# A change to a kernel

A Trainium2 kernel in raw Bass. Each change is traced through the code before it is run; then its result is given, and at the end why.

## The inputs

From the reference program:

~~~python
D_MODEL = 1024
BATCH = 1
SEQ = 512
DEPTH = 2
CHUNK = 64
HEAD_DIM = 64
ROPE_THETA = 10000.0
RMS_EPS = 1e-6
A_Q_HEADS = 8
A_KV_HEADS = 2
A_WINDOW = 128
A_WINDOW_CHUNKS = A_WINDOW // CHUNK
B_HEADS = 4
B_LEFT_CHUNKS = 8
REL_CLIP = 128
C_HEADS = 4
C_BLOCK = 128
D_FF = 2816
CONV_WIDTH = 3
A_Q = A_Q_HEADS * HEAD_DIM
A_KV = A_KV_HEADS * HEAD_DIM
B_HD = B_HEADS * HEAD_DIM
C_HD = C_HEADS * HEAD_DIM
IN_SPLITS = [A_Q, A_KV, A_KV, B_HD, B_HD, B_HD, C_HD, C_HD, C_HD, C_HEADS]
N_IN = sum(IN_SPLITS)
N_BRANCH = 3
kernel_name = "hybrid_gated_swa_chunkrel_fox_convglu"
_drawn_inputs = setup_inputs
def setup_inputs(seed: int = 0) -> dict:
    key = jax.random.key(seed)
    ks = jax.random.split(key, 20)
    f32 = jnp.float32
    def nrm(k, shape, scale):
        return jax.random.normal(k, shape, f32) * scale
    L = DEPTH
    return {
        "x": nrm(ks[0], (BATCH, SEQ, D_MODEL), 1.0),
        "norm1_g": 1.0 + nrm(ks[1], (L, D_MODEL), 0.02),
        "w_in": nrm(ks[2], (L, D_MODEL, N_IN), D_MODEL ** -0.5),
        "b_f": 3.0 + nrm(ks[3], (L, C_HEADS), 0.5),
        "sinks": nrm(ks[4], (L, A_Q_HEADS), 0.5),
        "rel_bias": nrm(ks[5], (L, B_HEADS, 2 * REL_CLIP + 1), 0.1),
        "w_gate": nrm(ks[6], (L, D_MODEL, N_BRANCH * D_MODEL), D_MODEL ** -0.5),
        "b_gate": nrm(ks[7], (L, N_BRANCH * D_MODEL), 0.02),
        "w_br_a": nrm(ks[8], (L, A_Q, D_MODEL), A_Q ** -0.5),
        "w_br_b": nrm(ks[9], (L, B_HD, D_MODEL), B_HD ** -0.5),
        "w_br_c": nrm(ks[10], (L, C_HD, D_MODEL), C_HD ** -0.5),
        "w_out": nrm(ks[11], (L, D_MODEL, D_MODEL), D_MODEL ** -0.5),
        "norm2_g": 1.0 + nrm(ks[12], (L, D_MODEL), 0.02),
        "w_up": nrm(ks[13], (L, D_MODEL, 2 * D_FF), D_MODEL ** -0.5),
        "conv_w": nrm(ks[14], (L, CONV_WIDTH, 2 * D_FF), CONV_WIDTH ** -0.5),
        "conv_b": nrm(ks[15], (L, 2 * D_FF), 0.02),
        "w_down": nrm(ks[16], (L, D_FF, D_MODEL), D_FF ** -0.5),
        "final_g": 1.0 + nrm(ks[17], (D_MODEL,), 0.02),
    }
def setup_inputs(seed=0):
    import zlib
    import numpy as np
    out = dict(_drawn_inputs(seed))
    spreads = {}
    factors = {'norm1_g': 5.404,
     'sinks': 8.0,
     'rel_bias': 6.722,
     'b_gate': 8.0,
     'norm2_g': 2.786,
     'final_g': 2.873}
    for name, (base, spread) in spreads.items():
        noise = np.random.default_rng([zlib.crc32(name.encode()), seed]).standard_normal(out[name].shape)
        drawn = base * np.exp(spread * noise) if base else spread * noise
        out[name] = __import__('jax').numpy.asarray(drawn.astype(out[name].dtype))
    for name, factor in factors.items():
        out[name] = (out[name] * factor).astype(out[name].dtype)
    return out
~~~

## The kernel

This version passes the check below. Parts that the changes do not touch are left out, as marked.

~~~python
from contextlib import ExitStack
import concourse.bass as bass
import numpy as np
from concourse import mybir
F32 = mybir.dt.float32
F32R = mybir.dt.float32r
ACT = mybir.ActivationFunctionType
ALU = mybir.AluOpType
P = 128
L = 2
S = 512
D = 1024
C = D // P
T = S // P
HD = 64
Q_SCALE = HD ** -0.5
# ... lines 17 to 22 left out
HALVES = (12, 10)
# ... lines 24 to 31 left out
WIN = [("win", i) for i in range(18)]
GATES = [u for b in range(3) for p in range(C // 2)
         for u in (("gate", b, 2 * p), ("gate", b, 2 * p + 1), ("proj", b, p))]
WOUT = [("wout", m) for m in range(C)]
MIX = WIN + GATES + WOUT
NMIX = len(MIX)
NUP = 2 * FF
NDOWN = 2 * 2 * C
UNITS = NMIX + NUP + NDOWN
PROJ_K = (A_PAIRS, B_PAIRS, C_PAIRS)
PROJ_K0 = (0, A_PAIRS, A_PAIRS + B_PAIRS)
Q_WIN = {0: 0, 1: 1, 2: 2, 3: 3, 6: 4, 7: 5, 12: 6, 13: 7}
K_WIN = {4: 0, 8: 1, 9: 2, 14: 3, 15: 4}
V_WIN = {5: 0, 10: 1, 11: 2, 16: 3, 17: 4}
ROPE = [0, 1, 2, 3, 4]
V_AT = {7: 0, 12: 1, 13: 2, 18: 3, 19: 4}
AUG_AT = 15
REL_AT = 14
F_AT = (3, 2)
MEAN_AT = (1, 0)
CHUNK = 64
CHUNKS = S // CHUNK
A_STEPS = [(g, c) for g in range(A_PAIRS // 2) for c in range(CHUNKS)]
NA = len(A_STEPS)
STEPS = A_STEPS + [(p, t, s) for p in range(A_PAIRS, PAIRS) for t in range(T) for s in range(2)]
NSTEP = len(STEPS)
# ... lines 58 to 64 stand in the diff
QK_UNIT = 6
BURSTS = [4 * b + 3 for b in range(NA // 4)] + [NA + 8 * b + 7 for b in range(B_PAIRS + C_PAIRS)]
def steps_per_unit():
    last_a = NA + PV
    done = [0 if u < 6 else min(last_a, round(last_a * (u - 6) / 13)) for u in range(20)]
    done += [last_a + min(NSTEP - NA, round((NSTEP - NA) * (u - 19) / 24)) for u in range(20, NMIX)]
    first = [0] + done[:-1]
    return [b - a for a, b in zip(first, done)], first
N_STEPS, STEP0 = steps_per_unit()
def groups_of_mixer():
    ahead, inside, g = {}, {}, 0
    for u, unit in enumerate(MIX):
        ahead[u] = []
        if V_AT.get(u, 0) > 0:
            ahead[u].append(("v", V_AT[u], g))
            g += 1
        if u == AUG_AT:
            ahead[u] += [("aug", 0, g), ("aug", 1, g + 1)]
            g += 2
        n = 2 if unit[0] == "proj" else 1
        inside[u] = list(range(g, g + n))
        g += n
    return ahead, inside, g
AHEAD, INSIDE, GMIX = groups_of_mixer()
NBANK = 4
assert GMIX % NBANK == 0 and NMIX % SPL == 0 and NUP % RAW == 0 and NDOWN % RAW == 0
def const_array():
# ... lines 92 to 98 left out
    spread1 = np.zeros((P, 2))
    for f in range(4):
        for part in range(2):
            spread1[32 * f + 2 + part, 0] = spread1[32 * f + part, 1] = 1.0
    parts["spread1"] = spread1
    parts["own_rows"] = np.arange(P)[:, None] // 32 == np.arange(4)[None, :]
    parts["own_half"] = np.arange(P)[:, None] // HD == np.arange(2)[None, :]
    parts["eps"] = np.full((P, 1), EPS)
    return np.concatenate([parts[n] for n in CONST_AT], 1).astype(np.float32)
CONST_AT, CONST_COLS = {}, 0
for _name, _n in (("ident", P), ("mean", P), ("mask_b", P), ("mask_c", S),
                  ("spread1", 2), ("own_rows", 4), ("own_half", 2), ("eps", 1)):
    CONST_AT[_name] = (CONST_COLS, _n)
    CONST_COLS += _n
def spread_array():
    spread = np.zeros((4, 2, 2, P), np.float32)
    for f in range(4):
        for part in range(2):
            spread[f, 0, part, 32 * f + part] = 1.0
            spread[f, 1, part, 32 * f + 2 + part] = -1.0
    return spread.reshape(4, 4 * P)
def rotary_table():
    inv = np.float32(10000.0) ** (-np.arange(0, HD, 2, dtype=np.float32) / np.float32(HD))
    ang = np.arange(S, dtype=np.float32)[None, :] * inv.astype(np.float32)[:, None]
    rows = np.tile(ang, (P // (HD // 2), 1)).astype(np.float64)
    return np.stack([np.cos(rows), np.sin(rows)], 1).astype(np.float32)
def qk_items(i):
    p, j = i // 8 + 1, i % 8
    return SPLIT_QK[p][j:j + 1] if p < GROUPS else []
def width(step):
    return 2 * P if step < NA else (STEPS[step][1] + 1) * P
def window(c):
    return max(0, c - 1) * CHUNK
def turned_at(step):
    if step < NA:
        return STEPS[step][1] * P
    return sum(width(i) for i in range(NA + (step - NA) // 8 * 8 + step % 2, step, 2))
TURNED = max(turned_at(i) + width(i) for i in range(NSTEP))
def unit_cols(u):
    return PROJ_K[u[1]] * 2 * P if u[0] == "proj" else SLOT
def raw_slot(n):
    return n % RAW if n < NMIX else (n - NMIX) % RAW
RAW_PER_LAYER = [sum(1 for n in range(UNITS) if raw_slot(n) == s) for s in range(RAW)]
RAW_AT_FFN = [sum(1 for n in range(NMIX) if raw_slot(n) == s) for s in range(RAW)]
class Signal:
    def __init__(self, sem, per_layer, head=0):
        self.sem, self.per_layer, self.head = sem, per_layer, head
    def at(self, layer, n):
        return layer * self.per_layer + (n + 1 + self.head)
def build(nc, A):
    with ExitStack() as ctx:
        def sb(name, shape, dt=F32):
            return ctx.enter_context(nc.sbuf_tensor(name, shape, dt))
        def ps(name):
            return ctx.enter_context(nc.psum_tensor(name, [P, S], F32))
        def sem(name):
            return ctx.enter_context(nc.semaphore(name))
        def signal(name, per_layer, head=0):
# ... lines 157 to 159 left out
        act2 = sb("act2", [P, HALVES[0], 2, S], F32R)
# ... lines 161 to 182 left out
        spread1, own_rows, own_half, eps = const("spread1"), const("own_rows"), const("own_half"), const("eps")
# ... lines 184 to 187 left out
        wf = sb("wf", [P, C, 4])
        wf_st = sb("wf_st", [P, C, 36], F32R)
        wf_hi, wf_lo = wf_st[:, :, 0:4], wf_st[:, :, 32:36]
        stat = sb("stat", [P, 2, T])
        mx = sb("mx", [P, 8])
        nmx = sb("nmx", [P, 8])
        sums = sb("sums", [P, 8])
        sink_e = sb("sink_e", [P, 8])
        rsum = sb("rsum", [P, 8])
        nsink = sb("nsink", [P, 4])
        hi_f = hg[:, 0].bitcast(F32)
        x_in = q[:, :, :].rearrange("p c s -> p (c s)").rearrange("p (t d) -> p t d", t=T)
        out_st = x_in
        spread_in = v[0:4, 0].rearrange("p t d -> p (t d)")
        sq = [probT[:, i, 0:S] for i in range(2)]
        ssum = prob[2]
        f_lin, f_aux, f_min, f_cum = prob[0], prob[1], prob[2], probT[:, 0, 0:S]
        y_sum = [[prob[t][:, :] for t in range(T)], [rel[:, t, :] for t in range(T)]]
        y_gained = [out_st[:, t, 0:S] for t in range(T)]
        gain_row, junk = tab[:, :, :].rearrange("p i s -> p (i s)"), tmp[0][:, :]
        rot, vt = tmp, tmp[1]
        q_st = [act2[:, p] for p in range(PAIRS)]
        f_part = [act2[0:4, PAIRS - 1, i, :] for i in range(2)]
        acc = [q[:, m, :] for m in range(6)] + [k[:, 0, :], v[:, 0].rearrange("p t d -> p (t d)")]
        MERGED_AT = [0, 1, 2, 3, 4, 5, 8, 9]
# ... lines 213 to 222 stand in the diff
        def k_st(kc, s):
            return act2[:, PAIRS + 2 * (kc % 2) + s]
        HP = S + 2
        pads = q[:, :, :].rearrange("p c s -> p (c s)")[:, 0:4 * HP].rearrange("p (i s) -> p i s", i=4)
        hpad = [[pads[:, 2 * i + j, :] for j in range(2)] for i in range(2)]
        cv = [[k[:, 2 * i + j, :] for j in range(2)] for i in range(2)]
        th = [v[:, j].rearrange("p t d -> p (t d)") for j in range(2)]
        bank = [ps(f"dense{i}") for i in range(NBANK)]
        bank_s = [ps("scores0"), ps("scores1")]
        bank_t = ps("turned")
        bank_y = ps("branch")
        bank_r = [bank_s[0], bank_s[1], bank_t, bank_y]
        raw_in = [sem(f"raw_in{i}") for i in range(RAW)]
        warm = sem("warm")
        late_in = sem("late_in")
        half_in = sem("half_in")
        half_hi = sem("half_hi")
        half_lo = sem("half_lo")
        gains_in = sem("gains_in")
        const_in = sem("const_in")
        x_in_s = [sem(f"x_in{i}") for i in range(C // 2)]
        tab_in = sem("tab_in")
        small_in = sem("small_in")
        wf_in = sem("wf_in")
        relrow_in = sem("relrow_in")
# ... lines 248 to 269 left out
        qk_hi = signal("qk_hi", QK_AT[GROUPS])
        qk_lo = signal("qk_lo", QK_AT[GROUPS])
# ... lines 272 to 283 left out
        scores = signal("scores", NSTEP, 1)
# ... lines 285 to 345 left out
        for n_, u_ in enumerate(MIX):
            for kind_, c_, g_ in AHEAD[n_]:
                freed[g_] = ({"v": v_done, "aug": aug}[kind_], c_)
            for i_, g_ in enumerate(INSIDE[n_]):
                if u_[0] == "win":
                    freed[g_] = (rope_cos, u_[1]) if u_[1] in ROPE else (qkv, u_[1])
                elif u_[0] == "gate":
                    freed[g_] = (gate_x, u_[1] * C + u_[2])
                elif u_[0] == "proj":
# ... lines 355 to 362 left out
        def down_order(half):
            u = 0
            for m4 in range(0, C, 4):
                for part in range(2):
                    for m in range(m4, m4 + 4):
                        yield u, m, part
                        u += 1
        @block.sync
        def _(sp):
# ... lines 372 to 402 left out
            def load_down(l, half):
                cols = HALVES[half] // 2 * P
                for u, m, part in down_order(half):
# ... lines 406 to 408 left out
                    sp.dma_start(raw[:, s, 0:cols], A[f"w_down{half}"][l, 2 * m + part]).then_inc(raw_in[s], 16)
            def load_layer_head(l):
                sp.wait_ge(scores.sem, scores.at(l, -1))
# ... lines 412 to 459 left out
        def _(pe):
            mm = nc.tensor.matmul
            pe.sem_inc(used.sem, used.head)
            pe.sem_inc(turned.sem, turned.head)
            pe.sem_inc(pv.sem, pv.head)
            pe.sem_inc(scores.sem, scores.head)
            pe.sem_inc(v_turn.sem, v_turn.head)
            def split_mm(out, col, s, xhi, xlo, start, stop, m=P):
                a, b = whi[:, s, col:col + m], wlo[:, s, col:col + m]
                mm(out, a, xhi, start=start, stop=False)
                mm(out, a, xlo, start=False, stop=False)
                return mm(out, b, xhi, start=False, stop=stop)
            def bank_free(l, g):
                if g < NBANK:
                    pe.wait_ge(h_new.sem, h_new.at(l, g - NBANK))
                else:
                    sig, e = freed[g - NBANK]
                    pe.wait_ge(sig.sem, sig.at(l, e))
            def mean_squares(l, e):
                pe.wait_ge(ssum_done.sem, ssum_done.at(l, e * C - 1))
                mm(bank_t[:, :], mean, ssum[:, :], start=True, stop=True).then_inc(ms.sem, 1)
            def scores_free(l, i):
                if 0 <= i - 2 < NA:
                    pe.wait_ge(s_exp.sem, s_exp.at(l, i - 2))
                else:
                    pe.wait_ge(s_max.sem, s_max.at(l, i - 2))
            def step_scores_a(l, i):
                g, c = STEPS[i]
# ... lines 488 to 500 stand in the diff
                p, t, s = STEPS[i]
                w = width(i)
                scores_free(l, i)
                kc = p - 3
                k0 = 0
                forget = p >= A_PAIRS + B_PAIRS
                if s == 0 and t == 0:
                    pe.wait_ge(qk_lo.sem, qk_lo.at(l, QK_AT[p - 1] - 1))
                    if forget:
                        pe.wait_ge(aug.sem, aug.at(l, 1))
                b = bank_s[i % 2]
                n = w
                a, kk = q_st[p][:, s, t * P:(t + 1) * P], k_st(kc, s)
                mm(b[:, 0:n], a, kk[:, 0, k0:k0 + n], start=True, stop=False)
                last = mm(b[:, 0:n], a, kk[:, 1, k0:k0 + n], start=False, stop=not forget)
                if forget:
                    f = 2 * (p - A_PAIRS - B_PAIRS) + s
                    last = mm(b[:, 0:n], fq[:, f, t * P:(t + 1) * P], fk[:, 0:n], start=False, stop=True)
                last.then_inc(scores.sem, 1)
            def step_turn(l, i):
                pe.wait_ge(s_norm.sem, s_norm.at(l, i))
                pe.wait_ge(p_t.sem, p_t.at(l, i - 1))
                if i == 0:
                    pe.wait_ge(v_done.sem, v_done.at(l, 0))
                for j in range(width(i) // P):
# ... lines 526 to 528 left out
            def chunks_pv(l, b):
# ... lines 530 to 532 left out
                for c in range(4 * (b % 2), 4 * (b % 2) + 4):
                    k0 = window(c)
                    keys = v_odd[:, k0 // P, :] if k0 % P else v[:, 0, k0 // P, :]
                    for s in range(2):
                        r = slice(s * HD, (s + 1) * HD)
                        last = mm(pair(bank_y[r, :])[:, :, c % 4 * CHUNK:(c % 4 + 1) * CHUNK], keys[:, r],
                                  pair(probT[:, s, c * P:(c + 1) * P]), start=True, stop=True)
                last.then_inc(pv.sem, 1)
            def pair_pv(l, p):
# ... lines 542 to 545 left out
                for t in range(T):
                    i = BURSTS[p] - 7 + 2 * t
                    nk, at = width(i) // P, turned_at(i)
                    for j in range(nk):
                        for s in range(2):
                            last = mm(bank_y[s * HD:(s + 1) * HD, t * P:(t + 1) * P],
                                      v[:, vc, t + 1 - nk + j, s * HD:(s + 1) * HD],
# ... lines 553 to 570 left out
            def ahead(l, n):
                if n == F_AT[l]:
                    pe.wait_ge(wf_lo_s.sem, wf_lo_s.at(l, 0))
                    pe.wait_ge(rms.sem, rms.at(l, 0))
                    for c in range(C):
                        if c > 0:
                            mm(bank_t[0:4, :], wf_hi[:, c, :], hg[:, 1, c, :], start=False, stop=False)
                        last = mm(bank_t[0:36, :], wf_st[:, c, :], hg[:, 0, c, :], start=c == 0, stop=c == C - 1)
                        if c == 0:
                            mm(bank_t[0:4, :], wf_hi[:, c, :], hg[:, 1, c, :], start=False, stop=False)
                    last.then_inc(f_ps.sem, 1)
                if V_AT.get(n) == 0:
                    pe.wait_ge(f_x.sem, f_x.at(l, 2))
                    pe.wait_ge(qkv.sem, qkv.at(l, 5))
                    for j in range(CHUNKS // 2 - 1):
                        nc.tensor.transpose(bank_y[:, j * P:(j + 1) * P],
                                            vt[:, CHUNK + j * P:CHUNK + (j + 1) * P], ident[:, :])
                    turn_v(l, 0, bank_t).then_inc(v_turn.sem, 1)
                for kind, c, g in AHEAD[n]:
                    bank_free(l, g)
                    if kind == "v":
                        last = turn_v(l, c, bank[g % 4])
                        last.then_inc(v_turn.sem, 1)
                    else:
                        pe.wait_ge(spread_r, 1)
                        pe.wait_ge(f_lo.sem, f_lo.at(l, 0))
                        mm(bank[g % 4][:, :], spread[:, c, 0, :], f_part[0], start=True, stop=False)
                        mm(bank[g % 4][:, :], spread[:, c, 1, :], f_part[1], start=False, stop=True).then_inc(group.sem, 1)
            def mixer_tiles(u):
                if u[0] in ("win", "gate"):
                    return [(0, c * P, hg[:, 0, c, :], hg[:, 1, c, :], c == 0, c == C - 1) for c in range(C)]
                if u[0] == "wout":
                    return [(0, c * P, act2[:, MERGED_AT[c], 0, :], act2[:, MERGED_AT[c], 1, :], c == 0, c == C - 1)
                            for c in range(C)]
                n, c0 = PROJ_K[u[1]], PROJ_K0[u[1]]
                return [(i, c * 2 * P + i * P, act2[:, c0 + c, 0, :], act2[:, c0 + c, 1, :], c == 0, c == n - 1)
# ... lines 607 to 654 left out
            def down(l, half):
                nk = HALVES[half] // 2
                for u, m, part in down_order(half):
                    f = DOWN0[half] + u
                    pe.wait_ge(w_lo.sem, w_lo.at(l, NMIX + f))
                    if part == 0 and m < NBANK:
                        pe.wait_ge(hp.sem, hp.at(l, 2 * (PAIR0[half] + HALVES[half]) - NBANK + m))
                    elif part == 0:
                        done = (h_mid.sem, h_mid.at(l, m - NBANK)) if half == 0 else (h_new.sem, h_new.at(l, C + m - NBANK))
                        pe.wait_ge(*done)
                    for c in range(nk):
                        ch = part * nk + c
                        if m == 0:
                            pe.wait_ge(glu_lo.sem, glu_lo.at(l, PAIR0[half] + ch))
                        last = split_mm(bank[m % 4][:, :], c * P, f % SPL, act2[:, ch, 0, :], act2[:, ch, 1, :],
                                        part == 0 and c == 0, part == 1 and c == nk - 1)
# ... lines 671 to 678 left out
            def down_last(l):
                def tile(dh, g, t, last_g):
                    s = (DOWN0[1] + dh * LAST_GROUPS + g) % SPL
                    for c in range(2):
# ... lines 683 to 686 left out
                        a_hi, a_lo = act2[:, ch, 0, t * P:(t + 1) * P], act2[:, ch, 1, t * P:(t + 1) * P]
                        mm(bank[t][:, :], a_hi, a, start=ch == 0, stop=False)
                        mm(bank[t][:, :], a_hi, b, start=False, stop=False)
                        last = mm(bank[t][:, :], a_lo, a, start=False, stop=last_g and c == 1)
# ... lines 691 to 724 left out
            for _ in range(WARM):
                mm(bank_t[0:36, 0:2 * P], zeros[:, 0:36], zeros[:, 0:2 * P], start=True, stop=True)
# ... lines 727 to 744 left out
        def _(act):
            fn = nc.scalar.activation
            act.sem_inc(p_t.sem, p_t.head)
            act.sem_inc(gate_t.sem, gate_t.head)
            def split_hi(l, n, s, r, arrived, cols):
                act.wait_ge(raw_in[r], arrived)
                act.wait_ge(used.sem, used.at(l, n - SPL))
                fn(whi[:, s, 0:cols], raw[:, r, 0:cols], ACT.Copy).then_inc(w_hi.sem, 1)
# ... lines 753 to 756 left out
            def gained_hi(m, row, ready):
                act.wait_ge(h_new.sem, ready)
                fn(hg[:, 0, m, :], h[:, m, :], ACT.Copy, scale=gain(row, m)).then_inc(hg_hi.sem, 1)
            def square(m, ready, free_sq):
# ... lines 761 to 763 left out
                fn(sq[m % 2][:, :], h[:, m, :], ACT.Square).then_inc(sq_done.sem, 1)
# ... lines 765 to 772 left out
            def root(l, e):
                act.wait_ge(ms.sem, ms.at(l, e))
                fn(rt[:, :], bank_t[:, :], ACT.Sqrt, bias=eps).then_inc(rms.sem, 1)
# ... lines 776 to 779 left out
            fn(sums[:, 1:2], sums[:, 0:1], ACT.Square)
            def first_hi(c):
                act.wait_ge(x_in_s[c // 2], 16)
                fn(hg[:, 0, c, :], h[:, c, :], ACT.Copy, scale=gain(0, c)).then_inc(hg_hi.sem, 1)
            def first_square(c):
                if c >= 2:
                    act.wait_ge(ssum_done.sem, c - 1)
                to = ssum if c == 0 else sq[c % 2]
                fn(to[:, :], h[:, c, :], ACT.Square).then_inc(sq_done.sem, 1)
            act.wait_ge(half_in, 16)
            fn(whi[:, 0, 0:SLOT // 2], raw[:, 0, 0:SLOT // 2], ACT.Copy).then_inc(half_hi, 1)
            act.wait_ge(gains_in, 16)
            for c in range(C):
                first_hi(c)
                if c == 0:
                    act.dma_start(h[:, 6:8, :], A["x"][:, 6:8, :]).then_inc(x_in_s[3], 16)
                if c == 1:
                    act.wait_ge(raw_in[0], 16)
                    fn(whi[:, 0, SLOT // 2:SLOT], raw[:, 0, SLOT // 2:SLOT], ACT.Copy).then_inc(w_hi.sem, 1)
            act.dma_start(conv[:, :], A["conv"]).then_inc(late_in, 16)
            act.dma_start(spread_in, A["spread"]).then_inc(late_in, 16)
            def forget_abs(l):
                act.wait_ge(small_in, 16 * l + 16)
                act.wait_ge(f_x.sem, f_x.at(l, 2))
                fn(f_aux[0:4, :], f_lin[0:4, :], ACT.Abs, bias=small[0:4, 3 * C + 8:3 * C + 9]).then_inc(f_abs.sem, 1)
            def forget_exp(l):
                act.wait_ge(f_abs.sem, f_abs.at(l, 0))
                fn(f_aux[0:4, :], f_aux[0:4, :], ACT.Exp, scale=-1.0).then_inc(f_exp.sem, 1)
            def forget_log(l):
                act.wait_ge(f_exp.sem, f_exp.at(l, 0))
                fn(f_aux[0:4, :], f_aux[0:4, :], ACT.Ln, bias=1.0).then_inc(f_log.sem, 1)
            def forget_hi(l):
                act.wait_ge(f_sum.sem, f_sum.at(l, 0))
                fn(f_part[0], f_cum[0:4, :], ACT.Copy).then_inc(f_hi.sem, 1)
            def split_qk_hi(l, item):
                kind, c, s, to = item
                unit = {v: u for u, v in (Q_WIN if kind[0] == "q" else K_WIN).items()}[c]
# ... lines 817 to 825 stand in the diff
                    fn(k_st(c, s)[to * HD:(to + 1) * HD, 0, :], k[r, c, :], ACT.Copy).then_inc(qk_hi.sem, 1)
            def step_exp_a(l, i):
                _, c = STEPS[i]
                r, w = 2 * (i % 4), P if c > 0 else CHUNK
                act.wait_ge(turned.sem, turned.at(l, i - NPROB))
                act.wait_ge(s_neg.sem, s_neg.at(l, i))
                for s in range(2):
                    last = fn(prob[i % NPROB][:, s * P:s * P + w], bank_s[i % 2][:, s * P:s * P + w], ACT.Exp,
                              bias=nmx[:, r + s:r + s + 1], accum_out=sums[:, r + s:r + s + 1])
                act.wait_ge(s_sink.sem, s_sink.at(l, i))
                fn(sink_e[:, r:r + 2], sink_e[:, r:r + 2], ACT.Exp).then_inc(s_exp.sem, 1)
            def step_exp(l, i):
                if i < NA:
                    return step_exp_a(l, i)
                p, _, s = STEPS[i]
                w, r = width(i), i % 4
                act.wait_ge(s_neg.sem, s_neg.at(l, i))
                fn(prob[i % NPROB][:, 0:w], prob[i % NPROB][:, 0:w], ACT.Exp, bias=nmx[:, r:r + 1],
                   accum_out=sums[:, r:r + 1]).then_inc(s_exp.sem, 1)
            def step_copy(l, i):
                w, at = width(i), turned_at(i)
                act.wait_ge(turned.sem, turned.at(l, i))
                if i < NA:
                    if i % 4 == 0:
                        act.wait_ge(pv.sem, pv.at(l, max(-1, i // 4 - 2)))
                    fn(probT[:, :, at:at + P], pair(bank_t[:, 0:w]), ACT.Copy).then_inc(p_t.sem, 1)
# ... lines 852 to 854 left out
                fn(probT[:, i % 2, at:at + w], bank_t[:, 0:w], ACT.Copy).then_inc(p_t.sem, 1)
            def branch_hi(l, p):
                act.wait_ge(pv.sem, pv.at(l, p))
                if p < A_PAIRS:
                    fn(branch_a(p, 0), pair(bank_y[:, :]), ACT.Copy).then_inc(y_hi.sem, 1)
                    return
                fn(act2[:, p, 0, :], bank_y[:, :], ACT.Copy).then_inc(y_hi.sem, 1)
# ... lines 862 to 870 left out
            def rotate(l, n):
# ... lines 872 to 875 left out
                scale = Q_SCALE if n in Q_WIN else 1.0
                for r in range(4):
                    src, sign = (r + 1, -scale) if r % 2 == 0 else (r - 1, scale)
                    last = fn(rot[n % 2][32 * r:32 * r + 32, :], bank[g % 4][32 * src:32 * src + 32, :], ACT.Copy, scale=sign)
                last.then_inc(rotated.sem, 1)
            def merged_hi(l, m):
                act.wait_ge(summed.sem, summed.at(l, 2 * C + m))
                fn(act2[:, MERGED_AT[m], 0, :], acc[m], ACT.Copy, scale=0.5).then_inc(m_hi.sem, 1)
            def after(l, n):
# ... lines 885 to 887 left out
                if u[0] == "gate":
# ... lines 889 to 893 left out
                    fn(t[:, :], t[:, :], ACT.Tanh, scale=0.5, bias=gate_b[:, e:e + 1]).then_inc(gate_t.sem, 1)
# ... lines 895 to 900 left out
            def conv_tap2(l, i, jj, pair):
                act.wait_ge(hp.sem, hp.at(l, 2 * pair + i))
                act.wait_ge(glu_lo.sem, glu_lo.at(l, pair - 2))
                fn(cv[i][jj], hpad[i][jj][:, 2:HP], ACT.Identity, scale=cpar(l, i * FF + pair, 2),
                   bias=cpar(l, i * FF + pair, 3)).then_inc(tap2.sem, 1)
            def up_pair(l, half, j, jj, before):
                f, pair = UP0[half] + 2 * j, PAIR0[half] + j
                if not (half == 0 and isinstance(j, int) and j == 0):
                    split_hi_ffn(l, f, 2 * jj, SLOT)
                if before:
                    conv_tap2(l, 0, 1 - jj, pair - 1)
# ... lines 912 to 914 left out
            def gated(l, half, j, jj):
                pair = PAIR0[half] + j
                conv_tap2(l, 1, jj, pair)
                act.wait_ge(tap0.sem, tap0.at(l, 2 * pair))
                fn(th[jj], cv[0][jj], ACT.Tanh, scale=0.5).then_inc(tanh.sem, 1)
                act.wait_ge(glu.sem, glu.at(l, pair))
                fn(act2[:, dsl(j, 1), 0, :].rearrange("p c s -> p (c s)"), th[jj], ACT.Copy).then_inc(glu_hi.sem, 1)
            def down_last(l, last):
                for u in range(LAST_UNITS):
# ... lines 924 to 929 left out
                    if u == 2:
                        fn(stat[:, 1, 0:1], eps, ACT.Sqrt)
                    if u in (3, LAST_GROUPS + 2):
# ... lines 933 to 935 left out
                        for t in range(T):
                            act.wait_ge(fin_tr, dh * T + t + 1)
                            fn(y_sum[dh][t], bank_r[t][:, :], ACT.Copy).then_inc(fin_res, 1)
                    if u == LAST_GROUPS + 1:
                        for t in range(T):
# ... lines 941 to 943 left out
                            fn(junk, y_sum[0][t], ACT.Square, accum_out=mx[:, t:t + 1]).then_inc(fin_sq, 1)
            for l in range(L):
                for n in range(NMIX):
                    if n + 1 == NMIX:
                        split_hi_ffn(l, 0, 0, SLOT)
                    elif l > 0 or n not in (1, 2):
                        split_hi_mixer(l, n + 1)
                    if l == 0 and n == 0:
# ... lines 952 to 956 left out
                        fn(stat[:, 1, 0:1], eps, ACT.Sqrt)
                    if n == 0:
                        act.wait_ge(wf_in, 16 * l + 16)
                        act.wait_ge(wf_zero, 2)
                        fn(wf_hi, wf[:, :, :], ACT.Copy).then_inc(wf_hi_s.sem, 1)
# ... lines 962 to 978 left out
                    if n == QK_UNIT:
                        for item in SPLIT_QK[0]:
# ... lines 981 to 985 left out
                for half in range(2):
                    last = HALVES[half] - 1
                    if half == 0:
                        fn(stat[:, 1, 0:1], eps, ACT.Sqrt)
# ... lines 990 to 1001 left out
                    for u, m, part in down_order(half):
# ... lines 1003 to 1010 left out
                        done = [done[1], m if part == 1 else None]
# ... lines 1012 to 1016 left out
            def final_out(t):
                act.wait_ge(fin_rec, t + 1)
                fn(out_st[:, t, 0:S], y_gained[t], ACT.Copy, scale=stat[:, 1, t:t + 1]).then_inc(o_fin_a, 1)
            act.wait_ge(fin_bias, 1)
            act.wait_ge(fin_yg, T)
            for t in range(T):
                act.wait_ge(fin_sum, T + t + 1)
                fn(junk, y_sum[1][t], ACT.Square, accum_out=nmx[:, t:t + 1]).then_inc(fin_sq, 1)
                act.wait_ge(fin_sq, T + t + 1)
                fn(stat[:, 0, t:t + 1], nmx[:, t:t + 1], ACT.Sqrt, scale=1.0 / D,
# ... lines 1027 to 1031 left out
        def _(dve):
# ... lines 1033 to 1040 left out
            def split_lo(l, n, s, r, cols):
                dve.wait_ge(w_hi.sem, w_hi.at(l, n))
                ve.tensor_tensor(wlo[:, s, 0:cols], raw[:, r, 0:cols], whi[:, s, 0:cols].bitcast(F32),
                                 ALU.subtract).then_inc(w_lo.sem, 1)
# ... lines 1045 to 1048 left out
            ve.tensor_tensor(wlo[:, 0, 0:SLOT // 2], raw[:, 0, 0:SLOT // 2], whi[:, 0, 0:SLOT // 2].bitcast(F32),
                             ALU.subtract).then_inc(half_lo, 1)
            dve.wait_ge(gains_in, 16)
            for c in range(C):
                dve.wait_ge(x_in_s[c // 2], 16)
                dve.wait_ge(hg_hi.sem, c + 1)
                ve.scalar_tensor_tensor(out=hg[:, 1, c, :], in0=h[:, c, :], scalar=gain(0, c), in1=hi_f[:, c, :],
                                        op0=ALU.mult, op1=ALU.subtract).then_inc(hg_lo.sem, 1)
                if c == 1:
                    dve.wait_ge(w_hi.sem, w_hi.at(0, 0))
                    ve.tensor_tensor(wlo[:, 0, SLOT // 2:SLOT], raw[:, 0, SLOT // 2:SLOT],
                                     whi[:, 0, SLOT // 2:SLOT].bitcast(F32), ALU.subtract).then_inc(w_lo.sem, 1)
# ... lines 1061 to 1064 left out
            def norm_lo(l, e, m, row):
                dve.wait_ge(hg_hi.sem, hg_hi.at(l, e))
                ve.scalar_tensor_tensor(out=hg[:, 1, m, :], in0=h[:, m, :], scalar=gain(row, m), in1=hi_f[:, m, :],
                                        op0=ALU.mult, op1=ALU.subtract).then_inc(hg_lo.sem, 1)
# ... lines 1069 to 1071 left out
            def scale_tables(l):
                dve.wait_ge(rt_done.sem, rt_done.at(l, 0))
                dve.wait_ge(tab_in, 16 * l + 16)
                for i in range(2):
                    ve.tensor_tensor(tab[:, i, :], tab[:, i, :], rt[:, :], ALU.mult).then_inc(tab_r.sem, 1)
                dve.wait_ge(tab_r.sem, tab_r.at(l, 1))
            def forget_x(l):
                dve.wait_ge(f_ps.sem, f_ps.at(l, 0))
                ve.tensor_tensor(f_aux[0:4, :], bank_t[32:36, :], rt[32:36, :], ALU.mult).then_inc(f_x.sem, 1)
                ve.tensor_tensor(f_lin[0:4, :], bank_t[0:4, :], rt[0:4, :], ALU.mult).then_inc(f_x.sem, 1)
                dve.wait_ge(f_x.sem, f_x.at(l, 1))
                ve.tensor_tensor(f_lin[0:4, :], f_lin[0:4, :], f_aux[0:4, :], ALU.add).then_inc(f_x.sem, 1)
            def forget_sum(l):
                dve.wait_ge(f_abs.sem, f_abs.at(l, 0))
                dve.wait_ge(small_in, 16 * l + 16)
                ve.tensor_scalar(f_min[0:4, :], f_lin[0:4, :], small[0:4, 3 * C + 8:3 * C + 9], 0.0,
                                 ALU.add, ALU.min).then_inc(f_mn.sem, 1)
                dve.wait_ge(f_mn.sem, f_mn.at(l, 0))
                dve.wait_ge(f_log.sem, f_log.at(l, 0))
                ve.tensor_tensor_scan(f_cum[0:4, :], f_min[0:4, :], f_aux[0:4, :], 0.0,
                                      ALU.add, ALU.subtract).then_inc(f_sum.sem, 1)
            def mask_rel(l):
                dve.wait_ge(relrow_in, 16 * l + 16)
                for i in range(4):
                    ve.tensor_tensor(rel[:, i, S - P:S], rel[:, i, S - P:S], mask_b, ALU.add).then_inc(rel_m.sem, 1)
            def forget_lo(l):
                dve.wait_ge(f_hi.sem, f_hi.at(l, 0))
                ve.tensor_tensor(f_part[1], f_cum[0:4, :], f_part[0].bitcast(F32), ALU.subtract).then_inc(f_lo.sem, 1)
            def split_qk_lo(l, n, item):
                kind, c, s, to = item
# ... lines 1102 to 1113 stand in the diff
                                     ALU.subtract).then_inc(qk_lo.sem, 1)
                else:
                    ve.tensor_tensor(k_st(c, s)[to * HD:(to + 1) * HD, 1, :], k[r, c, :],
                                     k_st(c, s)[r, 0, :].bitcast(F32), ALU.subtract).then_inc(qk_lo.sem, 1)
            def step_max_a(l, i):
                g, c = STEPS[i]
                r, w = 2 * (i % 4), P if c > 0 else CHUNK
                if i == 0:
                    dve.wait_ge(small_in, 16 * l + 16)
                    ve.tensor_scalar(nsink[:, :], small[:, 3 * C:3 * C + 4], -1.0, None, ALU.mult).then_inc(sink_n.sem, 1)
                    dve.wait_ge(sink_n.sem, sink_n.at(l, 0))
                if c == 0:
                    wait_alone(dve, "dve", turned.sem, turned.at(l, i - NPROB))
                    ve.memset(pair(prob[i % NPROB][:, 0:2 * P])[:, :, CHUNK:P], 0.0)
                dve.wait_ge(scores.sem, scores.at(l, i))
                ve.tensor_reduce(mx[:, r:r + 2], pair(bank_s[i % 2][:, 0:2 * P])[:, :, 0:w], mybir.AxisListType.X,
                                 ALU.max, negate=True).then_inc(s_max.sem, 1)
                dve.wait_ge(s_max.sem, s_max.at(l, i))
                ve.tensor_tensor(nmx[:, r:r + 2], mx[:, r:r + 2], nsink[:, 2 * g:2 * g + 2],
                                 ALU.min).then_inc(s_neg.sem, 1)
                dve.wait_ge(s_neg.sem, s_neg.at(l, i))
                ve.tensor_tensor(sink_e[:, r:r + 2], nmx[:, r:r + 2], nsink[:, 2 * g:2 * g + 2],
                                 ALU.subtract).then_inc(s_sink.sem, 1)
            def step_max(l, i):
                if i < NA:
# ... lines 1139 to 1147 left out
                dve.wait_ge(scores.sem, scores.at(l, i))
                wait_alone(dve, "dve", turned.sem, turned.at(l, i - NPROB))
                ve.tensor_tensor_reduce(out=prob[i % NPROB][:, 0:w], in0=bank_s[i % 2][:, 0:w], in1=bias, scale=1.0,
# ... lines 1151 to 1153 left out
                ve.tensor_scalar(nmx[:, r:r + 1], mx[:, r:r + 1], -1.0, None, ALU.mult).then_inc(s_neg.sem, 1)
            def step_norm_a(l, i):
# ... lines 1156 to 1161 left out
                both = pair(prob[i % NPROB][:, 0:2 * P])
                ve.tensor_tensor(both, both, rsum[:, r:r + 2].unsqueeze(2).to_broadcast([P, 2, P]),
                                 ALU.mult).then_inc(s_norm.sem, 1)
            def step_norm(l, i):
# ... lines 1166 to 1172 left out
                ve.tensor_scalar(prob[i % NPROB][:, 0:w], prob[i % NPROB][:, 0:w], rsum[:, r:r + 1], None,
                                 ALU.mult).then_inc(s_norm.sem, 1)
            def branch_lo(l, p):
                dve.wait_ge(y_hi.sem, y_hi.at(l, p))
                if p < A_PAIRS:
                    ve.tensor_tensor(branch_a(p, 1), pair(bank_y[:, :]), branch_a(p, 0).bitcast(F32),
                                     ALU.subtract).then_inc(y_lo.sem, 1)
                    return
                ve.tensor_tensor(act2[:, p, 1, :], bank_y[:, :], act2[:, p, 0, :].bitcast(F32),
                                 ALU.subtract).then_inc(y_lo.sem, 1)
            def attention_step(l, i):
# ... lines 1184 to 1189 left out
                for item in qk_items(i - 1):
                    p = (i - 1) // 8 + 1
                    split_qk_lo(l, QK_AT[p] + SPLIT_QK[p].index(item), item)
            def ahead(l, n):
# ... lines 1194 to 1200 left out
                for kind, c, g in AHEAD[n]:
                    if kind == "v":
                        dve.wait_ge(v_turn.sem, v_turn.at(l, c))
                        ve.tensor_copy(v[:, c].rearrange("p t d -> p (t d)"), bank[g % 4][:, :]).then_inc(v_done.sem, 1)
                    else:
                        dve.wait_ge(group.sem, group.at(l, c))
                        if c == 0:
                            for f in range(4):
                                last = ve.tensor_scalar(fq[:, f, :], bank[g % 4][:, :], spread1[:, 0:1],
                                                        own_rows[:, f:f + 1], ALU.add, ALU.mult)
# ... lines 1211 to 1213 left out
            def after(l, n):
# ... lines 1215 to 1220 left out
                if u[0] == "win":
                    i = u[1]
                    if i in ROPE:
                        scale = Q_SCALE if i in Q_WIN else 1.0
                        dst = q[:, Q_WIN[i], :] if i in Q_WIN else k[:, K_WIN[i], :]
                        dve.wait_ge(rotated.sem, rotated.at(l, i))
                        ve.scalar_tensor_tensor(out=dst, in0=b[:, :], scalar=scale, in1=tab[:, 0, :],
                                                op0=ALU.mult, op1=ALU.mult).then_inc(rope_cos.sem, 1)
                        turned_half = rot[i % 2][:, :]
                        ve.tensor_tensor(turned_half, turned_half, tab[:, 1, :], ALU.mult).then_inc(rope_sin.sem, 1)
# ... lines 1231 to 1233 left out
                    elif i in Q_WIN:
                        ve.scalar_tensor_tensor(out=q[:, Q_WIN[i], :], in0=b[:, :], scalar=Q_SCALE, in1=rt[:, :],
                                                op0=ALU.mult, op1=ALU.mult).then_inc(qkv.sem, 1)
                    elif i in K_WIN:
                        ve.tensor_tensor(k[:, K_WIN[i], :], b[:, :], rt[:, :], ALU.mult).then_inc(qkv.sem, 1)
                    else:
                        dve.wait_ge(v_turn.sem, v_turn.at(l, V_WIN[i] - 1))
                        ve.tensor_tensor(vt[:, :], b[:, :], rt[:, :], ALU.mult).then_inc(qkv.sem, 1)
                elif u[0] == "gate":
                    ve.tensor_tensor(tmp[u[2] % 2][:, :], b[:, :], rt[:, :], ALU.mult).then_inc(gate_x.sem, 1)
                elif u[0] == "proj":
                    for i in range(2):
# ... lines 1246 to 1254 left out
                        if u[1] == 0:
                            ve.scalar_tensor_tensor(out=acc[m], in0=t[:, :], scalar=1.0, in1=bi[:, :],
                                                    op0=ALU.add, op1=ALU.mult).then_inc(summed.sem, 1)
                        else:
                            ve.scalar_tensor_tensor(out=t[:, :], in0=t[:, :], scalar=1.0, in1=bi[:, :],
                                                    op0=ALU.add, op1=ALU.mult).then_inc(prod.sem, 1)
                            dve.wait_ge(prod.sem, prod.at(l, e - C))
                            ve.tensor_tensor(acc[m], acc[m], t[:, :], ALU.add).then_inc(summed.sem, 1)
                    if u[1] == 2:
                        for m in (2 * u[2], 2 * u[2] + 1):
                            dve.wait_ge(m_hi.sem, m_hi.at(l, m))
                            ve.scalar_tensor_tensor(out=act2[:, MERGED_AT[m], 1, :], in0=acc[m], scalar=0.5,
                                                    in1=act2[:, MERGED_AT[m], 0, :].bitcast(F32),
                                                    op0=ALU.mult, op1=ALU.subtract).then_inc(m_lo.sem, 1)
# ... lines 1269 to 1273 left out
            def hp_evac(l, half, i, j, jj):
                dve.wait_ge(used.sem, used.at(l, NMIX + UP0[half] + 2 * j + i))
                ve.tensor_tensor(hpad[i][jj][:, 2:HP], bank[2 * jj + i][:, :], rt[:, :], ALU.mult).then_inc(hp.sem, 1)
            def taps(l, half, i, j, jj):
                pair = PAIR0[half] + j
                e = 2 * pair + i
                dve.wait_ge(tap2.sem, tap2.at(l, e))
                ve.scalar_tensor_tensor(out=cv[i][jj], in0=hpad[i][jj][:, 1:HP - 1], scalar=cpar(l, i * FF + pair, 1),
                                        in1=cv[i][jj], op0=ALU.mult, op1=ALU.add).then_inc(tap1.sem, 1)
                dve.wait_ge(tap1.sem, tap1.at(l, e))
                ve.scalar_tensor_tensor(out=cv[i][jj], in0=hpad[i][jj][:, 0:S], scalar=cpar(l, i * FF + pair, 0),
                                        in1=cv[i][jj], op0=ALU.mult, op1=ALU.add).then_inc(tap0.sem, 1)
            def gated(l, half, j, jj):
                pair = PAIR0[half] + j
                taps(l, half, 1, j, jj)
                dve.wait_ge(tanh.sem, tanh.at(l, pair))
                ve.scalar_tensor_tensor(out=th[jj], in0=th[jj], scalar=1.0, in1=cv[0][jj],
                                        op0=ALU.add, op1=ALU.mult).then_inc(silu.sem, 1)
                dve.wait_ge(silu.sem, silu.at(l, pair))
                dve.wait_ge(tap0.sem, tap0.at(l, 2 * pair + 1))
                ve.scalar_tensor_tensor(out=th[jj], in0=th[jj], scalar=0.5, in1=cv[1][jj],
                                        op0=ALU.mult, op1=ALU.mult).then_inc(glu.sem, 1)
            def gated_lo(l, half, j, jj):
                pair = PAIR0[half] + j
                dve.wait_ge(glu_hi.sem, glu_hi.at(l, pair))
                to = act2[:, dsl(j, 1), :, :].rearrange("p c i s -> p (c i) s")
                ve.tensor_tensor(to[:, 1, :], th[jj], to[:, 0, :].bitcast(F32), ALU.subtract).then_inc(glu_lo.sem, 1)
# ... lines 1301 to 1306 left out
            def up_pair(l, half, j, jj, before, before2):
# ... lines 1308 to 1312 left out
                elif before and half == 0:
# ... lines 1314 to 1319 left out
                elif half == 1:
# ... lines 1321 to 1329 left out
            def down_last(l, last):
# ... lines 1331 to 1351 left out
                ve.tensor_scalar(sums[:, 0:T], mx[:, 0:T], 1.0 / D, eps, ALU.mult, ALU.add).then_inc(fin_bias, 1)
            def halve_gate_bias(l):
                dve.wait_ge(small_in, 16 * l + 16)
                ve.tensor_scalar(gate_b[:, :], small[:, 0:3 * C], 0.5, None, ALU.mult).then_inc(half_b.sem, 1)
            for l in range(L):
                for n in range(NMIX):
                    if n + 1 == NMIX:
                        split_lo_ffn(l, 0, 0, SLOT)
                    elif l > 0 or n not in (1, 2):
# ... lines 1361 to 1368 left out
                    if n == 0:
                        dve.wait_ge(wf_hi_s.sem, wf_hi_s.at(l, 0))
                        ve.tensor_tensor(wf_lo, wf[:, :, :], wf_hi.bitcast(F32),
                                         ALU.subtract).then_inc(wf_lo_s.sem, 1)
# ... lines 1373 to 1395 left out
                    if n == QK_UNIT:
                        for i, item in enumerate(SPLIT_QK[0]):
# ... lines 1398 to 1403 left out
                for half in range(2):
# ... lines 1405 to 1414 left out
                    for u, m, part in down_order(half):
# ... lines 1416 to 1427 left out
                        done = m if part == 1 else None
# ... lines 1429 to 1433 left out
            def final_out(t):
# ... lines 1435 to 1437 left out
                ve.scalar_tensor_tensor(out=out_st[:, t, S:2 * S], in0=y_sum[1][t], scalar=stat[:, 1, t:t + 1],
                                        in1=gain_row[:, S:2 * S], op0=ALU.mult, op1=ALU.mult).then_inc(o_fin_v, 1)
# ... lines 1440 to 1447 left out
        def _(pool):
# ... lines 1449 to 1469 left out
            for t in range(T):
                pool.wait_ge(fin_sum, t + 1)
                nc.gpsimd.tensor_tensor(y_gained[t], y_sum[0][t], gain_row[:, 0:S], ALU.mult).then_inc(fin_yg, 1)
def kernel(**inputs):
# ... lines 1474 to 1483 left out
    small[:, :, 3 * C:3 * C + 4] = np.broadcast_to(sinks, (L, 2, HD, 4)).reshape(L, P, 4)
# ... lines 1485 to 1492 left out
    heads = [h * HD + i for p in range(A_PAIRS) for h in (p, p + A_PAIRS) for i in range(HD)]
# ... lines 1494 to 1498 left out
    last = a["w_down"][L - 1, HALVES[0] * P:].reshape(LAST_GROUPS, 2, P, 2, S)
    last = last.transpose(3, 0, 2, 1, 4).reshape(LAST_UNITS, P, 2 * S)
# ... lines 1501 to 1513 left out
    for name, x in arrays.items():
        arrays[name] = np.ascontiguousarray(x)
        aps[name] = nc.dram_tensor(f"in_{name}", x.shape, F32, kind="ExternalInput").ap()
    aps["out"] = nc.dram_tensor("out_0", (1, S, D), F32, kind="ExternalOutput").ap()
# ... lines 1518 to 1520 left out
~~~

## The check

Each version is built for the chip and then run in the instruction-level simulator with its race detector on. The run must end, and the outputs must be finite and agree with the reference within bounds. A version can fail by a data race, a semaphore race, a deadlock, NaN or inf, wrong values, a read of memory that it has not written, or a refusal by the build. The simulator fills memory that was never written with NaN and refuses most reads of bytes that still belong to an earlier tile.

## Change 1, to the kernel above

~~~diff
--- before.py
+++ after.py
@@ -58,7 +58,9 @@
 GROUPS = NSTEP // 8
 TURN, PV = 3, 4
 NPROB = TURN + 1
-SPLIT_QK = [[("qa", 0, 0, 0), ("qa", 1, 0, 0), ("ka", 0, 0, 0), ("ka", 0, 1, 0)], [("qa", 2, 0, 0), ("qa", 3, 0, 0)]]
+SPLIT_QK = [[("qa", c, s, s) for c in range(2) for s in range(2)]
+            + [("k", 0, s, to) for s in range(2) for to in (s, 1 - s)],
+            [("qa", c, s, s) for c in range(2, 4) for s in range(2)]]
 SPLIT_QK += [[("q", p, s, s) for s in range(2)] + [("k", p - 3, s, to) for s in range(2) for to in (s, 1 - s)]
              for p in range(A_PAIRS, PAIRS)]
 QK_AT = [sum(len(x) for x in SPLIT_QK[:p]) for p in range(GROUPS + 1)]
@@ -213,10 +215,10 @@
         def pair(x):
             return x.rearrange("p (i n) -> p i n", i=2)
         ka_st = act2[:, PAIRS:PAIRS + 2]
-        def qa_st(g, part):
-            return act2[:, 2 * g + part].rearrange("p i n -> p (i n)")
-        def qa_rows(p, part):
-            return qa_st(p // 2, part).rearrange("p (c i n) -> p c i n", i=2, n=CHUNK)[:, :, p % 2, :]
+        def qa_st(g, s):
+            return act2[:, 2 * g + s].rearrange("p i n -> p (i n)")
+        def qa_rows(p, s, r):
+            return qa_st(p // 2, s).rearrange("p (c i n) -> p c i n", i=2, n=CHUNK)[r, :, p % 2, :]
         def branch_a(b, part):
             at = b % 2 * (S // 2)
             return act2[:, b // 2 * 2:b // 2 * 2 + 2, part, at:at + S // 2]
@@ -488,13 +490,12 @@
                 scores_free(l, i)
                 if c == 0:
                     pe.wait_ge(qk_lo.sem, qk_lo.at(l, QK_AT[g + 1] - 1))
-                b = pair(bank_s[i % 2][:, 0:2 * P])
                 k0 = window(c)
-                q_hi, q_lo = [qa_st(g, part)[:, c * P:(c + 1) * P] for part in range(2)]
-                k_hi, k_lo = [ka_st[:, :, part, k0:k0 + P] for part in range(2)]
-                mm(b, q_hi, k_hi, start=True, stop=False)
-                mm(b, q_hi, k_lo, start=False, stop=False)
-                mm(b, q_lo, k_hi, start=False, stop=True).then_inc(scores.sem, 1)
+                for s in range(2):
+                    b, a = bank_s[i % 2][:, s * P:(s + 1) * P], qa_st(g, s)[:, c * P:(c + 1) * P]
+                    mm(b, a, ka_st[:, s, 0, k0:k0 + P], start=True, stop=False)
+                    last = mm(b, a, ka_st[:, s, 1, k0:k0 + P], start=False, stop=True)
+                last.then_inc(scores.sem, 1)
             def step_scores(l, i):
                 if i < NA:
                     return step_scores_a(l, i)
@@ -817,9 +818,8 @@
                 act.wait_ge(qkv.sem, qkv.at(l, unit))
                 r = slice(s * HD, (s + 1) * HD)
                 if kind == "qa":
-                    fn(qa_rows(c, 0), q[:, c, :].rearrange("p (c n) -> p c n", n=CHUNK), ACT.Copy).then_inc(qk_hi.sem, 1)
-                elif kind == "ka":
-                    fn(ka_st[:, s, 0, :], k[:, 0, :], ACT.Copy, scale=own_half[:, s:s + 1]).then_inc(qk_hi.sem, 1)
+                    fn(qa_rows(c, s, r), q[r, c, :].rearrange("p (c n) -> p c n", n=CHUNK),
+                       ACT.Copy).then_inc(qk_hi.sem, 1)
                 elif kind == "q":
                     fn(q_st[c][r, s, :], q[r, c, :], ACT.Copy).then_inc(qk_hi.sem, 1)
                 else:
@@ -1102,12 +1102,9 @@
                 r = slice(s * HD, (s + 1) * HD)
                 dve.wait_ge(qk_hi.sem, qk_hi.at(l, n))
                 if kind == "qa":
-                    ve.tensor_tensor(qa_rows(c, 1), q[:, c, :].rearrange("p (c n) -> p c n", n=CHUNK),
-                                     qa_rows(c, 0).bitcast(F32), ALU.subtract).then_inc(qk_lo.sem, 1)
-                elif kind == "ka":
-                    ve.scalar_tensor_tensor(out=ka_st[:, s, 1, :], in0=k[:, 0, :], scalar=own_half[:, s:s + 1],
-                                            in1=ka_st[:, s, 0, :].bitcast(F32),
-                                            op0=ALU.mult, op1=ALU.subtract).then_inc(qk_lo.sem, 1)
+                    other = slice((1 - s) * HD, (2 - s) * HD)
+                    ve.tensor_tensor(qa_rows(c, s, other), q[r, c, :].rearrange("p (c n) -> p c n", n=CHUNK),
+                                     qa_rows(c, s, r).bitcast(F32), ALU.subtract).then_inc(qk_lo.sem, 1)
                 elif kind == "q":
                     other = slice((1 - s) * HD, (2 - s) * HD)
                     ve.tensor_tensor(q_st[c][other, s, :], q[r, c, :], q_st[c][r, s, :].bitcast(F32),
~~~

### Trace

1. The hunks in order.
- `SPLIT_QK`: group 0 becomes four `qa` items plus four `k` items with c=0; group 1 becomes four `qa` items. `QK_AT` follows.
- `qa_st(g, s)` and `qa_rows(p, s, r)`: `act2[:, 2g+s]` now belongs to side s rather than to hi or lo, and rows r are selected.
- `step_scores_a`: three matmuls over 256 columns become two per side over 128 columns, in `bank_s[i % 2]`, with one `scores` increment.
- `split_qk_hi`: `qa` copies 64 rows; the `ka` arm is removed.
- `split_qk_lo`: `qa` writes the opposite 64 rows; the `ka` arm is removed.

2. Counts. A_PAIRS=4 and B_PAIRS=C_PAIRS=2, so PAIRS=8, NA=16, NSTEP=16+32=48 and GROUPS=6. Group sizes are now 8, 4, 6, 6, 6, 6, so `QK_AT` = 0, 8, 12, 18, 24, 30, 36. Both signals take `QK_AT[GROUPS]` = 36 as `per_layer`, so layer 1 starts at 36. Does `qk_items` still cover each group? It gives `SPLIT_QK[p][j:j+1]` for j in 0..7, and no group from 1 onward exceeds 6. Group 0 is walked whole at `n == QK_UNIT`. Items within a group are distinct tuples, so `.index(item)` on the Vector side yields 0, 1, 2, 3 in group 1. Every increment has one number.

3. The item tuple. `kind, c, s, to = item` receives ("qa", c, s, s), so s selects r = 0:64 or 64:128. For "k", c=0, `K_WIN` inverted gives unit 4; for "qa" c=0..3 it gives units 0..3. The wait `qkv.at(l, unit)` therefore names the producer of the tile read. At QK_UNIT=6 unit 4 precedes the work. Does any "ka" survive to reach the final `else`? The list has none.

4. The keys. `k_st(0, s)` is `act2[:, 8 + 2*0 + s]`, the very slots of `ka_st = act2[:, 8:10]`. For s=0: item to=0 copies k rows 0:64 to part 0 rows 0:64, and Vector writes the remainder to part 1 rows 0:64. Item to=1 copies the same k rows to part 0 rows 64:128, and the remainder goes to part 1 rows 64:128, using in1 `k_st(c, s)[r, 0, :]`, written by the earlier item. For s=1, to=1 comes first, so again rows r exist before to=0. All 128 rows and 512 columns of both parts are written.

5. The queries. For c=0, s=0: Scalar writes `qa_st(0,0)` rows 0:64 at columns chunk*128 + 0..63, shape [64, 8, 64]; c=1 fills 64..127 of each. Vector writes rows 64:128 at the same columns with q minus hi from rows 0:64. For s=1, `act2[:, 1]` has hi in rows 64:128 and lo in rows 0:64. Group 1 fills `act2[:, 2]` and `act2[:, 3]` alike. Source `q[r, c, :]` rearranges to [64, 8, 64], matching. No row of the four slots stays unwritten.

6. The arithmetic. Side s, first matmul: rows r give q_hi·k_hi, the other rows q_lo·k_hi of the same head. Second: q_hi·k_lo + q_lo·k_lo. The sum is the full product, slightly more exact than three terms. Does each row half meet the right KV head? `heads` places p and p+4 in one tile, so rows 0:64 pair with KV head 0 and rows 64:128 with KV head 1, and `k[:, 0]` carries both. Masking by `own_half` is replaced by the row duplication, so its removal loses nothing here.

7. The output layout. Previously `pair(bank)` with `ka_st[:, :, part, ...]` put side s at columns s*128. Now `s * P:(s + 1) * P` does. Step 0: k0=0. Step 4: k0=192. Step 7: k0=384, ending at 512, in range. For c=0 `step_max_a` reads only the first 64 of each 128. Group 1 step 8 reads `qa_st(1, s)[:, 0:128]`. Values land where the maximum and exponential read them.

8. Written-bits. Does the start of side 1 spoil side 0? The Trainium skill page on PSUM says `first_mm` clears bits of the whole 2 KiB bank but leaves data. Side 0 has had both its matmuls by then and receives no further accumulation. Side 1's second matmul finds its own bits set. The question closes with the serial order in `for s in range(2)`.

9. The score waits. PE waits for `qk_lo.at(l, QK_AT[g + 1] - 1)`: value 8 for g=0 and 12 for g=1, plus any head. Each lo waits for its hi: `dve.wait_ge(qk_hi.sem, qk_hi.at(l, n))`, so the last lo covers all hi copies. The increment hangs on the last matmul; the TensorE page states matmuls complete in program order, so side 0 is done too. `scores_free` still stands before the first write to the bank.

10. Could group 1's later items be too late and lock? They are indexed at steps 0..3 on Scalar and one step later on Vector, while the reader is step 8. B pair 4 items (steps 8..13) go to `act2[:, 4]` and slots 10, 11, disjoint. Pair 5 overwrites slots 8, 9 from step 18 on, after A's last score step by index; the count of that group and its slots are untouched. Scalar's attention body, which sets its lookahead, is left out.

11. Branch outputs over the queries. `branch_a(0, part)` writes `act2[:, 0:2, part, 0:256]`, holding chunks 0, 1 (part 0) and 4, 5 (part 1). The old scores read the same slots and columns for both terms, and `branch_hi` waits on `pv`, which the same PE queue issues after those scores under PV=4. The last scores for a chunk remain at the same step, so that gap is not narrowed.

12. Layer 1's first writes. Scalar now writes `act2[:, 1]` and `act2[:, 3]` directly, formerly Vector's. Is the old PE read finished? The copy waits on `qkv` of this layer, which follows a PE group issued after the down projections; Vector's previous `glu_lo` writes precede that same `qkv` in its chain. Ordered. `f_part` occupies slot 7 and is untouched.

13. Legality. Vector's inputs q[r] and `qa_rows(c, s, r)` start on one partition, 0 or 64, so the differing-quadrant hazard on the VectorE page does not arise; output at the other half is the form used by "q". Matmul operands stay F32R, 128 by 128, one bank. No allocation grows.

14. Weighing. No fault is found. The riskiest new access is PE reading the opposite rows of `qa_st(g, s)` written by Vector, closed by the `qk_lo` wait at `QK_AT[g + 1] - 1`. What remains open is only whether left-out lines carry a hard-coded count. The forecast is a pass.

Verdict before the run: it passes the check (chance of passing: 88 in 100).

### Result

The version failed with a data race.

~~~text
RaceCondition: Single-core race (core 0)
WRITE(act2) without proper synchronization with prior op READ(act2) which is PE instruction #234, but this WRITE is only synchronized with PE instructions through #221.
Prior Instruction I-1024 :  PE Matmult out=[dt.float32@scores1_set+128:[[512, 128], [1, 128]]] in=[dt.float32r@act2_set+9728:[[12288, 128], [1, 128]], dt.float32r@act2_set+1152:[[12288, 128], [1, 128]]] start_tensor_calc=False stop_tensor_calc=True tile_size=(128, 128) tile_position=(0, 0)  update:S[scores]++1
Current Instruction I-9933 : DVE TensorTensor wait:S[qk_hi]>=8 out=[dt.float32r@act2_set+9728:[[12288, 64], [1, 512]]] in=[dt.float32@k_set+163840:[[2560, 64], [1, 512]], dt.float32@act2_set+795648:[[12288, 64], [1, 512]]] op=AluOpType.subtract  update:S[qk_lo]++1
Prior Instruction Traceback:
  File 
~~~

## Trying a fix

The late write is Vector's: act2 offset 9728 is slot 9, part 1, rows 0:64, read from k rows 64:128. With its wait `qk_hi>=8`, that is layer 0's item 7, ("k", 0, 1, 0). The earlier read is PE's step 1, side 1, which the `qk_lo` wait for 8 should place after all eight items. So item 7 is issued twice. `attention_step` calls `qk_items(i - 1)`; at i=0 the argument is -1, so p = -1 // 8 + 1 = 0 and j = 7. `SPLIT_QK[0][7:8]` was empty with four items; the change's new `SPLIT_QK` holds eight. The repeat also adds an uncounted `qk_lo` increment. Group 0 must stay out of the lookahead; guarding `qk_items` serves every caller. The printed traceback is cut.

~~~diff
--- before.py
+++ after.py
@@ -127,5 +127,5 @@
 def qk_items(i):
     p, j = i // 8 + 1, i % 8
-    return SPLIT_QK[p][j:j + 1] if p < GROUPS else []
+    return SPLIT_QK[p][j:j + 1] if 0 < p < GROUPS else []
 def width(step):
     return 2 * P if step < NA else (STEPS[step][1] + 1) * P
~~~

For -1 the function now returns an empty list, so Vector issues item 7 only in the walk at `QK_UNIT`, and `qk_lo` again rises by 36 per layer. Arguments from 0 on give p of at least 1 and keep their items. No space or wait is added. The remaining risk is a fault in the new query layout or in layer 1 that this early stop hid; the printed waits show none, so a pass is likely. Chance of passing: 92 in 100.

The patched version passed the check.

The pass confirms that the repeated item caused the reported race and shows no second fault in the new layout; the patched version was not run on a chip. The loop that calls `attention_step` is left out, so the trip at i=0 is inferred from the instruction in the message; the pass supports it, because the guard changes only calls that give p of 0 or less. The guard cures the fault: it removes the extra write and its increment, adds no wait, and gives up no part of the change. The call `qk_items(i - 1)` could be skipped at i=0 in `attention_step` instead.

## Why change 1 failed

A wait for a count proves that named items are done only while no surplus increment can arrive before theirs. Before the change, the slice's emptiness at index 7 kept that true. The rewrite stores the same difference while `k` is unchanged; the surplus increment is worse. Layer 0 leaves 37, so layer 1's target 36+8=44 is met after seven items, and PE may read slot 9 early. That exposes a chip too; not run.

The trace in hindsight. Step 2 went wrong: "It gives `SPLIT_QK[p][j:j+1]` for j in 0..7, and no group from 1 onward exceeds 6." It assumed that p starts at 1 and closed with "Every increment has one number". The printed Vector caller is `qk_items(i - 1)`, and its first trip was not evaluated, although step 2 itself counted the new length of 8.

Step 10 noted that Vector runs "one step later" but did not evaluate that trip either. Step 9's target values 8 and 12 are right, and layer 0's 8 still proves its items finished. From the duplicate on, a target no longer does: 12 is met by eleven distinct items. Step 4's coverage of the keys holds, but it missed the second write to slot 9. Step 14 called the read of `qa_st(g, s)` closed by the `qk_lo` wait, which the surplus makes false after layer 0's target of 8. It left open only a hard-coded count in left-out lines, while the faulty call and list sat in printed ones. The patched version restores step 2's claim of one number per increment.

To carry over. When a change lengthens a list sliced by a step-derived index, evaluate the index at every caller's first and last trips, such as `i - 1` at i=0: Python floor division and modulo turn -1 into group 0, element 7, which an old shorter list hid as an empty slice.
